# A change to a kernel

A Trainium2 kernel in raw Bass. Each change is traced through the code before it is run; then its result is given, and at the end why.

## The inputs

From the reference program:

~~~python
D_MODEL = 1024
BATCH = 1
SEQ = 4096
DEPTH = 1
N_MIXERS = 2
GRID_W = 64
N_FOURIER_GROUPS = 4
FOURIER_GROUP_DIM = D_MODEL // N_FOURIER_GROUPS
N_HEADS = 16
HEAD_DIM = D_MODEL // N_HEADS
WIN_ROWS = 8
WIN_COLS = 16
N_EXPERTS = 32
N_GROUPS = 4
EXPERTS_PER_GROUP = N_EXPERTS // N_GROUPS
TOP_K = 2
D_EXPERT = D_MODEL // 2
ROUTE_BLOCK = 256
DEEPNORM_ALPHA = (2 * DEPTH) ** 0.25
DEEPNORM_BETA = (8 * DEPTH) ** -0.25
LN_EPS = 1e-5
N_FOURIER_LAYERS = (DEPTH + N_MIXERS - 1) // N_MIXERS
N_NA_LAYERS = DEPTH // N_MIXERS
kernel_name = 'hybrid_fnet_natten_grouped_moe_deepnorm'
_drawn_inputs = setup_inputs
def setup_inputs(seed: int = 0) -> dict:
    key = jax.random.key(seed)
    ks = jax.random.split(key, 14)
    f32 = jnp.float32
    def nrm(k, shape, scale):
        return jax.random.normal(k, shape, f32) * scale
    d_inv = D_MODEL ** -0.5
    return {
        'x': nrm(ks[0], (BATCH, SEQ, D_MODEL), 1.0),
        'fourier_w_in': nrm(ks[1], (N_FOURIER_LAYERS, D_MODEL, D_MODEL), d_inv),
        'fourier_w_out': nrm(ks[2], (N_FOURIER_LAYERS, D_MODEL, D_MODEL), d_inv * DEEPNORM_BETA),
        'na_w_qkv': nrm(ks[3], (N_NA_LAYERS, D_MODEL, 3 * D_MODEL), d_inv),
        'na_rpb': nrm(ks[4], (N_NA_LAYERS, N_HEADS, 2 * WIN_ROWS - 1, 2 * WIN_COLS - 1), 0.02),
        'na_w_out': nrm(ks[5], (N_NA_LAYERS, D_MODEL, D_MODEL), d_inv * DEEPNORM_BETA),
        'router_w': nrm(ks[6], (D_MODEL, N_EXPERTS), d_inv),
        'router_b': nrm(ks[7], (N_EXPERTS,), 0.01),
        'expert_w_gate': nrm(ks[8], (DEPTH, N_EXPERTS, D_MODEL, D_EXPERT), d_inv),
        'expert_w_up': nrm(ks[9], (DEPTH, N_EXPERTS, D_MODEL, D_EXPERT), d_inv),
        'expert_w_down': nrm(ks[10], (DEPTH, N_EXPERTS, D_EXPERT, D_MODEL), D_EXPERT ** -0.5 * DEEPNORM_BETA),
        'ln_g': 1.0 + nrm(ks[11], (DEPTH, 2, D_MODEL), 0.02),
        'ln_b': nrm(ks[12], (DEPTH, 2, D_MODEL), 0.02),
    }
def setup_inputs(seed=0):
    import zlib
    import numpy as np
    out = dict(_drawn_inputs(seed))
    spreads = {}
    factors = {}
    for name, (base, spread) in spreads.items():
        noise = np.random.default_rng([zlib.crc32(name.encode()), seed]).standard_normal(out[name].shape)
        drawn = base * np.exp(spread * noise) if base else spread * noise
        out[name] = __import__('jax').numpy.asarray(drawn.astype(out[name].dtype))
    for name, factor in factors.items():
        out[name] = (out[name] * factor).astype(out[name].dtype)
    return out
~~~

## The kernel

This version passes the check below. Parts that the changes do not touch are left out, as marked.

~~~python
from contextlib import ExitStack
import numpy as np
import concourse.bass as bass
from concourse import mybir
P = 128
S, D = 4096, 1024
N2 = S // P
GROUP_DIM = 256
NG = D // GROUP_DIM
CH = D // P
HALF = 512
E, EG, EPG = 32, 4, 8
F = 512
FC = F // P
PAIRS = P // 2
GROUPS = PAIRS // 4
TILES = S // P
LANES = P // 2
UNIT, MIDDLE, NARROW = 320, 288, 256
LISTS = E + EG
CAP = 35 * P
FILL = 512
STARTS = -(-S // UNIT)
MAX_UNITS = 2 * S // UNIT + E
SLOTS = 6
PIECES, GU_PIECES = 12, 8
# ... lines 27 to 35 left out
I32 = mybir.dt.int32
# ... lines 37 to 39 left out
ds = bass.ds
# ... lines 41 to 78 left out
    before = (np.arange(P)[:, None] < np.arange(P)[None, :]) * 1.0
# ... lines 80 to 88 left out
    at, cols, off = {}, [], 0
# ... lines 90 to 96 left out
def own_wait(eng, sem, value, gate):
    eng.wait_ge(sem, value)
    eng.sem_inc(gate, 1)
PASSES = ((0, 0), (0, 1), (1, 0))
class Steps:
    def __init__(self, eng, sem):
        self.eng, self.sem, self.start, self.k = eng, sem, 0, 0
    def begin(self, start):
        self.start, self.k = start, 0
    def link(self, ins):
        self.k += 1
        ins.then_inc(self.sem, 1)
        self.eng.wait_ge(self.sem, self.start + self.k)
# ... lines 110 to 113 left out
def is_first(g, n=1):
    return isinstance(g, int) and g < n
def s2_base(g):
    if isinstance(g, int):
        return 0 if g == 0 else 4 if g == 1 else 8 * (g - 1)
    return 8 * g - 8
def tr_base(g):
    if isinstance(g, int) and g >= GROUPS - 1:
        return 8 * g if g == GROUPS - 1 else 8 * (GROUPS - 1) + 4
    return 8 * g + 4
# ... lines 124 to 127 left out
def rep_last(v, n):
    return bass.AP(v.tensor, v.offset, [list(d) for d in v.ap] + [[0, n]])
def trunk_kernel(nc, x, w_in, w_out, router_w, router_b, w_gate, w_up, w_down, ln_g, ln_b,
# ... lines 131 to 133 left out
    lists = nc.dram_tensor("token_lists", [LISTS * CAP + P, 2], I32).ap()
    acc = nc.dram_tensor("sums", [S + FILL + P, D], F32).ap()
    with ExitStack() as ctx:
        def at(name, kib, cols, dt=F32):
# ... lines 138 to 142 left out
            def take(self, name, cols, dt=F32):
                self.byte, lo = self.byte + (cols * 4 + 31) // 32 * 32, self.byte
                assert self.byte <= self.end, name
                return at(name, lo / 1024, cols, dt)
        def sem(name):
            return ctx.enter_context(nc.semaphore(name))
        A = [at("a_hi", 0, CH * D, F32R), at("a_lo", 32, CH * D, F32R)]
        B = [at("b_hi", 64, CH * D, F32R), at("b_lo", 96, CH * D, F32R)]
        A, B = ([v.rearrange("p (c n) -> p c n", c=CH) for v in w] for w in (A, B))
# ... lines 152 to 164 left out
        edge = [at("edge_hi", 176, D, F32R), at("edge_lo", 180, D, F32R)]
        edge = [v.rearrange("p (c n) -> p c n", c=CH) for v in edge]
# ... lines 167 to 173 left out
        grow = Row(192, 200)
# ... lines 175 to 194 left out
        keep = Row(200, 207.8)
        cst = keep.take("cst", consts.shape[1])
# ... lines 197 to 204 stand in the diff
        eps_c, eps2_c = eps[:, 0:1], eps[:, 1:2]
        rb = keep.take("rb", E)
        mid = keep.take("mid", CH * NG)
        lent3 = keep.take("lent3", 6, I32)
        lent_in_t, lent, pad_d = (lent3[:, 2 * i:2 * i + 2] for i in range(3))
# ... lines 210 to 220 left out
            return v
# ... lines 222 to 227 stand in the diff
        onehot = [small("onehot0", 2, E), small("onehot1", 2, E)]
        top = [small("top0", 2, EG), small("top1", 2, EG)]
        kmax, gsum, geq = (small(n, 2, EG) for n in ("kmax", "gsum", "geq"))
        gmax, gden = small("gmax", 2), small("gden", 2)
        gk, destf = small("gk", 2, 2), small("destf", 2, 3)
# ... lines 233 to 235 left out
        f1, ident, before, ones = (cview(n) for n in ("f1", "ident", "before", "ones"))
        first, firstg, ebase, ustep = (cview(n) for n in ("first", "firstg", "ebase", "ustep"))
        unit_c, expert_c = cview("unit"), cview("expert")
        zer = bass.AP(before.tensor, before.offset, [list(before.ap[0]), [0, LANES]])
# ... lines 240 to 246 stand in the diff
        rwv = rw.rearrange("p (c e) -> p c e", c=CH)
        w_in_s = w_in_t.rearrange("p (c n) -> p c n", c=CH)
# ... lines 249 to 258 left out
        xt = [v.rearrange("p (m c n) -> p m c n", m=2, c=CH) for v in xt_t]
        rows = rows_t.rearrange("p (b s d) -> p b s d", b=2, s=2)
        hT = hT_t.rearrange("p (c s n) -> p c s n", c=CH, s=2)
        xrow_s = [v.rearrange("p (d c) -> p c d", c=CH) for v in xrow]
        pairs = [ctx.enter_context(nc.psum_tensor(f"ps{i}", [P, D], F32)) for i in range(4)]
        bank = [pairs[i // 2][:, (i % 2) * HALF:(i % 2 + 1) * HALF] for i in range(8)]
# ... lines 265 to 270 stand in the diff
        psLtab = bank[4][0:1, 0:2 * P]
# ... lines 272 to 281 left out
        xj_ps, xj_ev = sem("xj_ps"), sem("xj_ev")
        q_ps, p_ps, q_ev, p_ev = (sem(n) for n in ("q_ps", "p_ps", "q_ev", "p_ev"))
        var_ok, std_ok, hg_ok, h_ok = (sem(n) for n in ("var_ok", "std_ok", "hg_ok", "h_ok"))
        h_out = [sem("h_out0"), sem("h_out1")]
        lg_ps, sg_ok, st_ps, m_ok, rk_ps, rk_ev, gate_ok, dest_ok, list_out = (
# ... lines 287 to 293 stand in the diff
        tab_ok = sem("tab_ok")
        utab_made, utab_ps = sem("utab_made"), sem("utab_ps")
        ab_ps, ab_hi, ab_lo, xl_ev = sem("ab_ps"), sem("ab_hi"), sem("ab_lo"), sem("xl_ev")
# ... lines 297 to 303 stand in the diff
        silu_ok, hid_ok, hh_ev, hl_ev, hch_ev, hcl_ev = (
            sem(n) for n in ("silu_ok", "hid_ok", "hh_ev", "hl_ev", "hch_ev", "hcl_ev"))
        y0_ps, y1_ps, yc_ps, ya_ok, yd_ok, yx_ok, yc_ok = (
            sem(n) for n in ("y0_ps", "y1_ps", "yc_ps", "ya_ok", "yd_ok", "yx_ok", "yc_ok"))
        ln2_in = sem("ln2_in")
        glist_out, lcol_made, ltab_ps, ltab_ok = (sem(n) for n in ("glist_out", "lcol_made", "ltab_ps", "ltab_ok"))
        lent_in, lrow_in, lrow_out = sem("lent_in"), sem("lrow_in"), sem("lrow_out")
        lent_ok, lvar_ok, lstd_ok, lgain_ok, lfin_ok = (
            sem(n) for n in ("lent_ok", "lvar_ok", "lstd_ok", "lgain_ok", "lfin_ok"))
        lents_in, batch_ok = sem("lents_in"), sem("batch_ok")
# ... lines 314 to 339 left out
        def ab_dst(j, part):
            return (B, A)[j // B_JOBS][part][:, j % B_JOBS // 2, j % 2 * HALF:(j % 2 + 1) * HALF]
        def s2_bank(jj):
# ... lines 343 to 348 stand in the diff
            return xt[part][:, m, 2 * jj:2 * jj + 2, :].rearrange("p c (q n) -> p c q n", q=2)
# ... lines 350 to 379 left out
        def _(sp):
# ... lines 381 to 443 left out
            def load_entries(row):
                sp.dma_start(ent_in[:, 0:2, :], lists[ds(row, NARROW), :].rearrange("(k p) w -> p k w", p=P)
                             ).then_inc(entries_in, 16)
# ... lines 447 to 453 stand in the diff
                return sp.value_load(ltab[:, ds(u, 1)], min_val=0, max_val=MAX_LN)
            def load_piece(u, e, j):
                if not is_first(u) or j >= SLOTS:
                    sp.wait_ge(wlo_ok, PIECES * u + j - SLOTS + 1)
# ... lines 458 to 468 stand in the diff
            own_wait(sp, ent_ok, 1, sp_gate)
# ... lines 470 to 476 stand in the diff
                e = unit_expert(sp, u)
                for j in range(PIECES):
                    load_piece(u, e, j)
                    if j == 0:
                        tile = ln_slot(u)
                        own_wait(sp, lent_ok, u, sp_gate)
# ... lines 483 to 499 left out
        def _(pe):
# ... lines 501 to 584 left out
            def second_stage(g, i, b):
                base_j = s2_base(g)
                pe.wait_ge(yt_in[b], 32 * i + 32)
                for jj in range(4):
                    if jj < 2 and not is_first(g, 3):
                        pe.wait_ge(xj_ev, base_j - 1 + jj)
                    elif jj == 3:
                        pe.wait_ge(xj_ev, base_j + 1)
                        pe.wait_ge(xl_ev, 4 * g + 1)
                    for c in range(2):
                        for q in range(2):
                            lo = c * 256 + q * P
                            cc = 2 * jj + c
                            mm = nc.tensor.matmul(s2_bank(jj)[:, lo:lo + P],
# ... lines 599 to 620 stand in the diff
                    for s in range(2):
# ... lines 622 to 658 stand in the diff
                nc.tensor.matmul(r2, ones, msum[:, 0], start=True, stop=False)
                nc.tensor.matmul(r2, ones, msum[:, 1], start=False, stop=True).then_inc(rk_ps, 1)
            def group(g, i, b):
                pe.wait_ge(xj_ev, s2_base(g) + 4)
                pe.wait_ge(xl_ev, 4 * g + 4)
                if is_first(g):
                    pe.wait_ge(edge_ok, 2)
                product(g, 1, psQ, B, q_ev, q_ps, edge_row=is_first(g))
                if not is_first(g, 2):
                    turn_scores(g - 2)
                product(g, 0, psP, A, p_ev, p_ps)
                if not (isinstance(g, int) and g == GROUPS - 1):
                    second_stage(g + 1, i if b == 0 else i + 1, 1 - b)
                if not is_first(g, 2):
                    ranks(g - 2)
                if not is_first(g):
                    turn_rows(g - 1, 1 - b, tr_base(g))
                    router(g - 1, tr_base(g))
            second_stage(0, 0, 0)
            group(0, 0, 0)
            group(1, 0, 1)
# ... lines 680 to 693 stand in the diff
                                      start=True, stop=True)
            mm.then_inc(utab_ps, 1)
            pe.wait_ge(lcol_made, 1)
            for k in range(2):
                mm = nc.tensor.matmul(psLtab[:, k * P:(k + 1) * P], lcol[:, k:k + 1], ident,
# ... lines 699 to 706 left out
            def turn_x(k):
                for c in range(2 * k, 2 * k + 2):
                    for t in range(2):
                        lo = (c % 2) * NARROW + t * P
                        mm = nc.tensor.transpose(psT[k % 2][:, lo:lo + P], xrow_s[t][:, c, :], ident)
                mm.then_inc(x_ps, 1)
            def turn_xc():
# ... lines 714 to 716 left out
                mm.then_inc(xc_ps, 1)
            def gate_or_up(ps, w, k, n):
                for i, (l, r) in enumerate(PASSES):
                    for c in range(CH):
                        mm = nc.tensor.matmul(ps[k % 2][:, 0:n], w[l][:, c, k * P:(k + 1) * P],
                                              mxT[r][:, c, 0:n], start=(i == c == 0),
# ... lines 723 to 728 stand in the diff
                        pe.wait_ge(silu_ok, 4 * u + k - 1)
                    gate_or_up(psG, wg, k, n).then_inc(g_ps, 1)
                pe.wait_ge(wlo_ok, PIECES * u + GU_PIECES)
# ... lines 732 to 744 left out
            def down_c(u, h):
                cols = slice(h * HALF, (h + 1) * HALF)
                for r in range(2):
                    for c in range(FC):
                        mm = nc.tensor.matmul(psY[h], hidC[:, c, :], wd[r][:, c, cols],
                                              start=(r == c == 0), stop=(r == 1 and c == FC - 1))
# ... lines 751 to 760 stand in the diff
# ... lines 761 to 794 left out
                with pe.If(wide > 0):
# ... lines 796 to 800 left out
# ... lines 801 to 818 stand in the diff
        def _(act):
            def empty(dst, src, j):
                act.wait_ge(job_ps, j + 1)
                nc.scalar.copy(dst, src).then_inc(job_act, 1)
# ... lines 823 to 836 left out
            def empty_s2(g):
                for jj in range(4):
# ... lines 839 to 841 left out
                    a.then_inc(xj_ev, 1)
            def empty_turn(base_j, g):
                for jj in range(4):
                    act.wait_ge(xj_ps, base_j + jj + 1)
# ... lines 846 to 858 stand in the diff
                if not is_first(g):
                    empty_turn(tr_base(g), g - 1)
                    scores(g - 1)
                act.wait_ge(var_ok, g + 1)
                nc.scalar.activation(lnstd[:, 0:2], lnmv[:, 0:2, 1], ACT.Sqrt, bias=eps_c).then_inc(std_ok, 1)
# ... lines 864 to 877 left out
            def split(u, j):
                act.wait_ge(wraw_in[j % SLOTS], 16 * (PIECES // SLOTS * u + j // SLOTS + 1))
                nc.scalar.copy(piece(0, j), wraw[:, j % SLOTS, :]).then_inc(whi_ok, 1)
            def turn_x(u, k):
                act.wait_ge(x_ps, 4 * u + k + 1)
                nc.scalar.copy(mxT[0][:, 2 * k:2 * k + 2, 0:NARROW],
                               psT[k % 2].rearrange("p (c n) -> p c n", c=2)).then_inc(xh_ev, 1)
# ... lines 885 to 906 left out
            def unit(u, more):
# ... lines 908 to 937 left out
                with act.If(wide > 0):
                    y_cross(u, 0)
# ... lines 940 to 956 stand in the diff
# ... lines 957 to 962 left out
        def _(dve):
            step = Steps(dve, dve_step)
            link = step.link
# ... lines 966 to 972 stand in the diff
# ... lines 973 to 1006 left out
            def empty_s2(g):
                for jj in range(4):
# ... lines 1009 to 1012 left out
                    a.then_inc(xl_ev, 1)
            def statistics(src, s):
                nc.vector.bn_stats(lnst[:, s, 0, :], src[:, 0:HALF])
# ... lines 1016 to 1028 stand in the diff
                    a = nc.vector.tensor_tensor(rows[:, b, s, :], rows[:, b, s, :], psP[:, :], ALU.add)
                a.then_inc(p_ev, 1)
                dve.wait_ge(p_ev, g + 1)
                for s in range(2):
                    a = statistics(rows[:, b, s, :], s)
                a.then_inc(var_ok, 1)
            def rows_finish(g, b):
                dve.wait_ge(var_ok, g + 1)
                for s in range(2):
                    nc.vector.scalar_tensor_tensor(rows[:, b, s, :], rows[:, b, s, :], lnmv[:, s, 0:1], lng[:, :],
                                                   ALU.subtract, ALU.mult).then_inc(hg_ok, 1)
                dve.wait_ge(std_ok, g + 1)
                link(nc.vector.reciprocal(lnrs[:, 0:2], lnstd[:, 0:2]))
                for s in range(2):
                    dve.wait_ge(hg_ok, 2 * g + s + 1)
                    nc.vector.scalar_tensor_tensor(rows[:, b, s, :], rows[:, b, s, :], lnrs[:, s:s + 1], lnb[:, :],
                                                   ALU.mult, ALU.add).then_inc(h_ok, 1)
            def grp(v):
# ... lines 1047 to 1055 stand in the diff
                    link(nc.vector.tensor_reduce(top[k], grp(cur), AX, ALU.max))
                    link(nc.vector.tensor_tensor(grp(eq), grp(cur), rep_last(top[k], EPG), ALU.is_equal))
# ... lines 1058 to 1073 left out
                for k in range(2):
# ... lines 1075 to 1099 stand in the diff
                    link(nc.vector.tensor_reduce(
                        destf[:, :, k], eq, AX, ALU.add))
# ... lines 1102 to 1109 stand in the diff
                if not is_first(g, 2):
                    step.begin(2 * ROWS_STEPS + (ROUTE_STEPS + ROWS_STEPS) * (g - 2))
                    choose(g - 2)
                if not (isinstance(g, int) and g == GROUPS - 1):
# ... lines 1114 to 1123 stand in the diff
            dve.wait_ge(edge_read, 1)
            dve.wait_ge(edge_zero, 2)
            dve.wait_ge(xl_ev, 4)
            nc.vector.tensor_copy(edge[1][:, :, 0], xt[1][:, 1, :, 0].bitcast(F32)).then_inc(edge_read, 1)
            dve.wait_ge(edge_read, 2)
            nc.vector.tensor_copy(xt[1][:, 1, :, 0], zer[:, 0:CH]).then_inc(edge_ok, 1)
            dve.wait_ge(rb_in, 32)
            dve.wait_ge(ln_in, 32)
            group(0, 0, 0)
            group(1, 1, 0)
# ... lines 1134 to 1151 stand in the diff
            link(nc.vector.tensor_scalar_max(upick, upick, 1.0))
# ... lines 1153 to 1181 left out
            def turn_x(u, k):
                dve.wait_ge(xh_ev, 4 * u + k + 1)
                nc.vector.tensor_tensor(mxT[1][:, 2 * k:2 * k + 2, 0:NARROW],
                                        psT[k % 2].rearrange("p (c n) -> p c n", c=2),
                                        mxT[0][:, 2 * k:2 * k + 2, 0:NARROW].bitcast(F32),
                                        ALU.subtract).then_inc(xlo_ev, 1)
# ... lines 1188 to 1266 left out
            def unit(u, more):
# ... lines 1268 to 1304 left out
                with dve.If(wide > 0):
                    y_c(u, 0)
# ... lines 1307 to 1318 stand in the diff
            dve.wait_ge(ln2_in, 32)
# ... lines 1320 to 1345 left out
        def _(pool):
# ... lines 1347 to 1354 left out
            def fetch(g, i, b):
# ... lines 1356 to 1358 left out
                nc.gpsimd.tensor_copy(rowg[:, 2 * b:2 * b + 2], rowix[:, ds(2 * g, 2)]
                                      ).then_inc(rowg_ok, 1)
                own_wait(pool, rowg_ok, g + 1, pool_gate)
                for s in range(2):
                    pool.indirect_dma_start(
# ... lines 1364 to 1376 stand in the diff
                own_wait(pool, dest_ok, g + 1, pool_gate)
                for k in range(3):
# ... lines 1379 to 1386 stand in the diff
                    for dst in (hd, acc):
                        pool.indirect_dma_start(
                            dst, bass.IndirectOffsetOnAxis(ap=rowg[:, 2 * b + s:2 * b + s + 1], axis=0),
                            rows[:, b, s, :], None).then_inc(h_out[b], 16)
            def group(g, b, i):
# ... lines 1392 to 1403 stand in the diff
            pool.wait_ge(pad_out, 80)
# ... lines 1405 to 1408 left out
            with pool.Fori(1, GROUPS // 2 - 1) as i:
                for b in range(2):
# ... lines 1411 to 1425 stand in the diff
                    ).then_inc(xrow_in, 16)
# ... lines 1427 to 1432 stand in the diff
            def gathered(u):
# ... lines 1434 to 1439 stand in the diff
                                        yrow[t], None, compute_op=ALU.add).then_inc(done, 16)
            def turned(u):
                pool.wait_ge(x_ps, 4 * u + 4)
                own_wait(pool, xc_ps, u + 1, pool_gate)
            def ln_gather(u):
                if not is_first(u):
                    own_wait(pool, lrow_out, 16 * u, pool_gate)
                own_wait(pool, lent_in, 16 * u + 16, pool_gate)
                nc.gpsimd.tensor_copy(lent, lent_in_t).then_inc(lent_ok, 1)
                own_wait(pool, lent_ok, u + 1, pool_gate)
                pool.indirect_dma_start(lnrow, None, acc, bass.IndirectOffsetOnAxis(ap=lent[:, 0:1], axis=0)
                                        ).then_inc(lrow_in, 16)
# ... lines 1452 to 1455 left out
            def unit(u, ahead):
# ... lines 1457 to 1470 left out
                if ahead:
                    nc.gpsimd.tensor_copy(ent_now, ent_next).then_inc(entc_ok, 1)
                    own_wait(pool, entc_ok, u + 2, pool_gate)
                    ln_store(u + 1)
                if ahead == 2:
                    gathered(u + 2)
# ... lines 1477 to 1482 stand in the diff
            gathered(0)
            nc.gpsimd.tensor_copy(ent_now, ent_in).then_inc(ent_ok, 1)
            own_wait(pool, ent_ok, 1, entc_ok)
# ... lines 1486 to 1488 left out
            gather_c(1)
# ... lines 1490 to 1496 stand in the diff
            second_last = before_last(pool)
# ... lines 1498 to 1501 left out
            own_wait(pool, lrow_out, 16 * second_last + 32, pool_gate)
# ... lines 1503 to 1538 left out
~~~

## The check

Each version is built for the chip and then run in the instruction-level simulator with its race detector on. The run must end, and the outputs must be finite and agree with the reference within bounds. A version can fail by a data race, a semaphore race, a deadlock, NaN or inf, wrong values, a read of memory that it has not written, or a refusal by the build. The simulator fills memory that was never written with NaN and refuses most reads of bytes that still belong to an earlier tile. The race detector takes semaphore waits and drains, with what follows from them, as order. Queue order serves between TensorE's matmuls and transposes, except in the row-tile case below; on another engine it does not order a compute instruction's write after an earlier compute instruction's read, whatever the distance. It also counts as data races, when nothing orders them, two engines on one PSUM bank and 32-partition quadrant, reads included; two matmuls from different row tiles of one tiling mode into one bank and quadrant; and two Pool instructions in which different Q7 cores both read or both write the same 16 partitions, the cores being counted from each operand's start partition. A wait on an engine's compute instruction covers its earlier compute instructions. Most reads of SBUF or PSUM bytes last written under another tensor's name are refused, padding included.

## Change 1, to the kernel above

~~~diff
--- before.py
+++ after.py
@@ -197,8 +197,6 @@
         rowix = keep.take("rowix", TILES, I32)
         base = keep.take("base", LISTS)
         utab = keep.take("utab", 5 * LANES + 3, I32)[0:1, :]
-        desti = keep.take("desti", 6, I32)
-        payg = keep.take("payg", 12, I32)
         ent_t = [keep.take(n, 6, I32) for n in ("ent_in", "ent_next", "ent_now")]
         rowg = keep.take("rowg", 4, I32)
         eps = keep.take("eps", 2)
@@ -222,6 +220,8 @@
         lnst, lnmv = small("lnst", LB, 2, 6), small("lnmv", LB, 2)
         ln_cols = small("ln_cols", 3 * LB)
         lnstd, lnrs, lnsh = (ln_cols[:, LB * i:LB * i + LB] for i in range(3))
+        desti = [grow.take(f"desti{b}", 6, I32) for b in range(2)]
+        payg = [grow.take(f"payg{b}", 12, I32) for b in range(2)]
         scT = grow.take("scT", 2 * P)[0:E, :]
         sc, sel, sel2, eq = (small(n, 2, E) for n in ("sc", "sel", "sel2", "eq"))
         rank, msum = (small(n, 2, LISTS) for n in ("rank", "msum"))
@@ -240,7 +240,7 @@
         cs = cview("cs").rearrange("p (m k n) -> p m k n", m=2, k=2)
         alt = cview("alt").rearrange("p (g n) -> p g n", g=NG)
         m2t = m2s[:, :].rearrange("p (b q n) -> p b q n", b=2, q=2)
-        paygv = payg[:, :].rearrange("p (s k w) -> p s k w", s=2, k=3)
+        paygv = [v.rearrange("p (s k w) -> p s k w", s=2, k=3) for v in payg]
         lents = lents_t.rearrange("p (b w) -> p b w", w=2)
         ent = [v.rearrange("p (k w) -> p k w", w=2) for v in ent_t]
         ent_in, ent_next, ent_now = ent
@@ -265,6 +265,7 @@
         psP, psQ = pairs[0], pairs[1]
         psX = bank[4], bank[5], bank[7]
         psL, psS, psR = bank[6][0:E, 0:2 * P], bank[6][:, 2 * P:2 * P + 2 * E], bank[6][:, 3 * P:]
+        psL2, psS2, psR2 = bank[4][0:E, 0:2 * P], bank[4][:, 2 * P:2 * P + 2 * E], bank[4][:, 3 * P:]
         psG, psU = (bank[0], bank[1]), (bank[2], bank[3])
         psY, psT = (bank[4], bank[5]), (bank[6], bank[7])
         psTab = bank[0][0:1, 0:4 * P]
@@ -287,7 +288,7 @@
             sem(n) for n in ("lg_ps", "sg_ok", "st_ps", "m_ok", "rk_ps", "rk_ev", "gate_ok", "dest_ok",
                              "list_out"))
         pad_made, pad_out = sem("pad_made"), sem("pad_out")
-        ln_in, rowg_ok, payg_ok, made = (sem(n) for n in ("ln_in", "rowg_ok", "payg_ok", "made"))
+        ln_in, rowg_ok, payg_ok = (sem(n) for n in ("ln_in", "rowg_ok", "payg_ok"))
         dve_step = sem("dve_step")
         dve_gate, pool_gate, pe_gate = sem("dve_gate"), sem("pool_gate"), sem("pe_gate")
         edge_ok, edge_read, edge_zero = sem("edge_ok"), sem("edge_read"), sem("edge_zero")
@@ -297,7 +298,8 @@
         wraw_in = [sem(f"wraw_in{n}") for n in range(SLOTS)]
         whi_ok, wlo_ok = sem("whi_ok"), sem("wlo_ok")
         sp_gate = sem("sp_gate")
-        entries_in, ent_ok, entc_ok = sem("entries_in"), sem("ent_ok"), sem("entc_ok")
+        entries_in, entries_c_in, ent_ok, entc_ok = (
+            sem(n) for n in ("entries_in", "entries_c_in", "ent_ok", "entc_ok"))
         xrow_in, xcrow_in, y_out, yc_out = (sem(n) for n in ("xrow_in", "xcrow_in", "y_out", "yc_out"))
         g_ps, u_ps, x_ps, xc_ps, xh_ev, xch_ev, xlo_ev, xclo_ev = (
             sem(n) for n in ("g_ps", "u_ps", "x_ps", "xc_ps", "xh_ev", "xch_ev", "xlo_ev", "xclo_ev"))
@@ -343,6 +345,8 @@
             return psX[jj % 3]
         def turn_bank(jj):
             return psX[(jj + 4) % 3]
+        def last_bank(jj):
+            return psX[1 + jj % 2]
         def s2_src(jj):
             return s2_bank(jj).rearrange("p (c q m n) -> p c q m n", c=2, q=2, m=2)
         def s2_dst(part, m, jj):
@@ -447,7 +451,7 @@
                 for h in range(2):
                     sp.dma_start(ent_in[h * LANES:(h + 1) * LANES, 2:3, :],
                                  lists[ds(row + NARROW, LANES), :].rearrange("(k p) w -> p k w", p=LANES)
-                                 ).then_inc(entries_in, 16)
+                                 ).then_inc(entries_c_in, 16)
             def load_ln_tile(m):
                 sp.dma_start(lent_in_t, lists[ds(ln_start(sp, m), P), :]).then_inc(lent_in, 16)
             def ln_slot(u):
@@ -458,11 +462,14 @@
                 w, h = (wg_v, wu_v, wd_v)[j // 4], j % 4
                 sp.dma_start(wraw[:, j % SLOTS:j % SLOTS + 1, :], w[:, ds(e, 1), h, :]
                              ).then_inc(wraw_in[j % SLOTS], 16)
+            sp.wait_ge(pad_out, 80)
+            sp.dma_start(lent_in_t, lists[E * CAP:E * CAP + P, :]).then_inc(lent_in, 16)
             sp.wait_ge(q_ps, GROUPS)
             for j in range(SLOTS):
                 load_piece(0, 0, j)
             sp.wait_ge(list_out, 64 * GROUPS)
             load_entries(0)
+            own_wait(sp, xrow_in, 32, sp_gate)
             for j in range(SLOTS, PIECES):
                 load_piece(0, 0, j)
             sp.wait_ge(tab_ok, 1)
@@ -470,7 +477,6 @@
             load_entries(unit_row(sp, 1))
             sp.dma_start(lng2, bcast(ln_g[1], P)).then_inc(ln2_in, 16)
             sp.dma_start(lnb2, bcast(ln_b[1], P)).then_inc(ln2_in, 16)
-            sp.dma_start(lent_in_t, lists[E * CAP:E * CAP + P, :]).then_inc(lent_in, 16)
             sp.wait_ge(ltab_ok, 1)
             own_wait(sp, glist_out, 32 * GROUPS, sp_gate)
             def load_unit(u, more):
@@ -599,22 +605,24 @@
                                                   yt[:, b, q, cc * P:(cc + 1) * P],
                                                   m2t[:, b, q, :], start=True, stop=True)
                     mm.then_inc(xj_ps, 1)
+            def product_half(ps, m, w, h, edge_row=False):
+                cols = slice(h * HALF, (h + 1) * HALF)
+                if edge_row:
+                    for n, (l, r) in enumerate(PASSES):
+                        for c in range(CH):
+                            nc.tensor.matmul(ps[:, cols], edge[l][:, c, :], A[r][:, c, cols],
+                                             start=(n == 0 and c == 0), stop=False)
+                for n, (l, r) in enumerate(PASSES):
+                    for c in range(CH):
+                        mm = nc.tensor.matmul(ps[:, cols], xt[l][:, m, c, :], w[r][:, c, cols],
+                                              start=(n == 0 and c == 0 and not edge_row),
+                                              stop=(n == 2 and c == CH - 1))
+                return mm
             def product(g, m, ps, w, free, done, edge_row=False):
                 if not is_first(g):
                     pe.wait_ge(free, g)
-                for h in range(2):
-                    cols = slice(h * HALF, (h + 1) * HALF)
-                    if edge_row:
-                        for n, (l, r) in enumerate(PASSES):
-                            for c in range(CH):
-                                nc.tensor.matmul(ps[:, cols], edge[l][:, c, :], A[r][:, c, cols],
-                                                 start=(n == 0 and c == 0), stop=False)
-                    for n, (l, r) in enumerate(PASSES):
-                        for c in range(CH):
-                            mm = nc.tensor.matmul(ps[:, cols], xt[l][:, m, c, :], w[r][:, c, cols],
-                                                  start=(n == 0 and c == 0 and not edge_row),
-                                                  stop=(n == 2 and c == CH - 1))
-                mm.then_inc(done, 1)
+                product_half(ps, m, w, 0, edge_row)
+                product_half(ps, m, w, 1, edge_row).then_inc(done, 1)
             def turn_rows(g, b, base_j):
                 last = isinstance(g, int) and g >= GROUPS - 2
                 for hh in range(2):
@@ -622,37 +630,39 @@
                         jj = 2 * hh + s
                         if hh == 0:
                             pe.wait_ge(h_ok, 2 * g + 1 + s)
-                        if jj < 3:
-                            pe.wait_ge(xj_ev, base_j if last and jj == 0 else base_j - 2 + jj)
-                            if not last:
-                                pe.wait_ge(xl_ev, 4 * g + 10 + jj)
+                        if last:
+                            pe.wait_ge(xj_ev, base_j + max(jj - 1, 0))
+                        elif jj < 3:
+                            pe.wait_ge(xj_ev, base_j - 2 + jj)
+                            pe.wait_ge(xl_ev, 4 * g + 10 + jj)
                         else:
                             pe.wait_ge(xj_ev, base_j + 1)
+                        dst = (last_bank if last else turn_bank)(jj)
                         for c in range(4):
                             cc = 4 * hh + c
-                            mm = nc.tensor.transpose(turn_bank(jj)[:, c * P:(c + 1) * P],
+                            mm = nc.tensor.transpose(dst[:, c * P:(c + 1) * P],
                                                      rows[:, b, s, cc * P:(cc + 1) * P], ident)
                         mm.then_inc(xj_ps, 1)
-            def router(g, base_j):
+            def router(g, base_j, dst=psL):
                 if is_first(g):
                     pe.wait_ge(rb_in, 32)
-                else:
-                    pe.wait_ge(rk_ev, g)
+                elif dst is psL:
+                    pe.wait_ge(rk_ev, g - 1 if isinstance(g, int) and g == GROUPS - 1 else g)
                 for c in range(CH):
                     if c % 4 == 0:
                         pe.wait_ge(xj_ev, base_j + 2 + c // 2)
-                    mm = nc.tensor.matmul(psL, rwv[:, c, :], hT[:, c, :, :].rearrange("p s n -> p (s n)"),
+                    mm = nc.tensor.matmul(dst, rwv[:, c, :], hT[:, c, :, :].rearrange("p s n -> p (s n)"),
                                           start=(c == 0), stop=(c == CH - 1))
                 mm.then_inc(lg_ps, 1)
-            def turn_scores(g):
+            def turn_scores(g, dst=psS):
                 own_wait(pe, sg_ok, g + 1, pe_gate)
                 for s in range(2):
-                    mm = nc.tensor.transpose(psS[:, s * E:(s + 1) * E], scT[:, s * P:(s + 1) * P],
+                    mm = nc.tensor.transpose(dst[:, s * E:(s + 1) * E], scT[:, s * P:(s + 1) * P],
                                              ident[0:E, 0:E])
                 mm.then_inc(st_ps, 1)
-            def ranks(g):
+            def ranks(g, dst=psR):
                 pe.wait_ge(m_ok, g + 1)
-                r0, r1, r2 = (psR[:, i * LISTS:(i + 1) * LISTS] for i in range(3))
+                r0, r1, r2 = (dst[:, i * LISTS:(i + 1) * LISTS] for i in range(3))
                 nc.tensor.matmul(r0, before, msum[:, 0], start=True, stop=True)
                 nc.tensor.matmul(r1, before, msum[:, 1], start=True, stop=False)
                 nc.tensor.matmul(r1, ones, msum[:, 0], start=False, stop=True)
@@ -680,14 +690,24 @@
             with pe.Fori(1, GROUPS // 2 - 1) as i:
                 for b in range(2):
                     group(2 * i + b, i, b)
-            for b in range(2):
-                group(GROUPS - 2 + b, GROUPS // 2 - 1, b)
-            turn_scores(GROUPS - 2)
-            ranks(GROUPS - 2)
-            turn_rows(GROUPS - 1, 1, tr_base(GROUPS))
-            router(GROUPS - 1, tr_base(GROUPS))
-            turn_scores(GROUPS - 1)
-            ranks(GROUPS - 1)
+            g = GROUPS - 1
+            group(g - 1, GROUPS // 2 - 1, 0)
+            pe.wait_ge(xj_ev, s2_base(g) + 4)
+            pe.wait_ge(xl_ev, 4 * g + 4)
+            product(g, 1, psQ, B, q_ev, q_ps)
+            turn_scores(g - 2)
+            turn_rows(g - 1, 0, tr_base(g))
+            router(g - 1, tr_base(g), psL2)
+            ranks(g - 2)
+            pe.wait_ge(p_ev, g)
+            product_half(psP, 0, A, 0)
+            turn_scores(g - 1, psS2)
+            product_half(psP, 0, A, 1).then_inc(p_ps, 1)
+            ranks(g - 1, psR2)
+            turn_rows(g, 1, tr_base(GROUPS))
+            router(g, tr_base(GROUPS))
+            turn_scores(g)
+            ranks(g)
             pe.wait_ge(utab_made, 1)
             for k, col in enumerate((0, 1, 2, 6)):
                 mm = nc.tensor.matmul(psTab[:, k * P:(k + 1) * P], ucol[:, col:col + 1], ident,
@@ -723,6 +743,10 @@
                                               stop=(i == 2 and c == CH - 1))
                 return mm
             def first_products(u, n):
+                pe.wait_ge(xh_ev, 4 * u + 4)
+                pe.wait_ge(xlo_ev, 4 * u + 4)
+                pe.wait_ge(xch_ev, u + 1)
+                pe.wait_ge(xclo_ev, u + 1)
                 pe.wait_ge(wlo_ok, PIECES * u + 4)
                 for k in range(FC):
                     if k >= 2:
@@ -751,10 +775,6 @@
                 mm.then_inc(yc_ps, 1)
             def unit(u, more):
                 wide = unit_wide(pe, u)
-                pe.wait_ge(xh_ev, 4 * u + 4)
-                pe.wait_ge(xlo_ev, 4 * u + 4)
-                pe.wait_ge(xch_ev, u + 1)
-                pe.wait_ge(xclo_ev, u + 1)
                 full = unit_full(pe, u)
                 with pe.If(wide > 0):
                     with pe.If(full > 0):
@@ -801,18 +821,21 @@
                     down_c(u, 1)
                 with pe.Else():
                     pe.sem_inc(yc_ps, 2)
-            pe.wait_ge(xrow_in, 32)
-            turn_x(0)
-            turn_x(1)
-            for k in (2, 3):
-                pe.wait_ge(xlo_ev, k - 1)
-                turn_x(k)
-            pe.wait_ge(xlo_ev, 3)
+            def turn_first():
+                pe.wait_ge(xrow_in, 32)
+                turn_x(0)
+                turn_x(1)
+                for k in (2, 3):
+                    pe.wait_ge(xlo_ev, k - 1)
+                    turn_x(k)
             wide0 = unit_wide(pe, 0)
             with pe.If(wide0 > 0):
+                turn_first()
+                pe.wait_ge(xlo_ev, 3)
                 pe.wait_ge(xcrow_in, 16)
                 turn_xc()
             with pe.Else():
+                turn_first()
                 pe.sem_inc(xc_ps, 1)
             all_units(pe, unit)
         @block.scalar
@@ -846,13 +869,16 @@
                     if jj == 0 and not is_first(g):
                         act.wait_ge(lg_ps, g)
                     hh = jj // 2
+                    last = isinstance(g, int) and g >= GROUPS - 2
+                    src = (last_bank if last else turn_bank)(jj)
                     nc.scalar.copy(hT[:, 4 * hh:4 * hh + 4, jj % 2, :],
-                                   turn_bank(jj).rearrange("p (c n) -> p c n", c=4)).then_inc(xj_ev, 1)
+                                   src.rearrange("p (c n) -> p c n", c=4)).then_inc(xj_ev, 1)
             def scores(g):
                 act.wait_ge(lg_ps, g + 1)
                 if not is_first(g):
                     act.wait_ge(st_ps, g)
-                nc.scalar.activation(scT, psL, ACT.Sigmoid).then_inc(sg_ok, 1)
+                src = psL2 if isinstance(g, int) and g == GROUPS - 2 else psL
+                nc.scalar.activation(scT, src, ACT.Sigmoid).then_inc(sg_ok, 1)
             def group(g, b, last=False):
                 if not last:
                     empty_s2(g + 1)
@@ -940,17 +966,19 @@
                     y_cross(u, 1)
                 with act.Else():
                     act.sem_inc(yx_ok, 2)
+            for j in range(4):
+                split(0, j)
             empty_turn(tr_base(GROUPS), GROUPS - 1)
             scores(GROUPS - 1)
-            for j in range(4):
+            act.wait_ge(p_ps, GROUPS)
+            for j in range(4, SLOTS):
                 split(0, j)
-            act.wait_ge(p_ps, GROUPS)
-            for j in range(4, GU_PIECES):
-                split(0, j)
+            act.wait_ge(tab_ok, 1)
             for k in range(4):
                 turn_x(0, k)
-            act.wait_ge(tab_ok, 1)
             take_xc(0)
+            for j in range(SLOTS, GU_PIECES):
+                split(0, j)
             all_units(act, unit)
             def deviation(t, b):
                 act.wait_ge(fn_ok, t + 1)
@@ -966,7 +994,6 @@
             nc.vector.memset(eps_c, EPS)
             nc.vector.memset(eps2_c, EPS / ALPHA ** 2)
             nc.vector.memset(base[:, :], 0.0)
-            nc.vector.memset(payg.bitcast(F32), 0.0).then_inc(made, 1)
             dve.wait_ge(pad_made, 3)
             nc.vector.tensor_scalar(padl[0], padl[0], FILL - 1, S, ALU.bitwise_and, ALU.bitwise_or
                                     ).then_inc(pad_made, 1)
@@ -1016,13 +1043,14 @@
                 link(nc.vector.bn_stats(lnst[:, s, 1, :], src[:, HALF:D]))
                 dve.sem_inc(dve_gate, 1)
                 return nc.vector.bn_aggr(lnmv[:, s, :], lnst[:, s].rearrange("p h w -> p (h w)"))
-            def rows_ready(g, b, i):
+            def rows_cross(g, b, i):
                 dve.wait_ge(q_ps, g + 1)
                 dve.wait_ge(rows_in[b], 32 * i + 32)
                 nc.vector.scalar_tensor_tensor(rows[:, b, 0, :], rows[:, b, 0, :], ALPHA,
                                                psQ[:, :], ALU.mult, ALU.add)
                 nc.vector.scalar_tensor_tensor(rows[:, b, 1, :], rows[:, b, 1, :], ALPHA,
                                                psQ[:, :], ALU.mult, ALU.subtract).then_inc(q_ev, 1)
+            def rows_ready(g, b):
                 dve.wait_ge(p_ps, g + 1)
                 dve.wait_ge(q_ev, g + 1)
                 for s in range(2):
@@ -1047,9 +1075,9 @@
                 return v.rearrange("p s (g j) -> p s g j", j=EPG)
             first_g = bass.AP(first.tensor, first.offset,
                               [list(first.ap[0]), [0, 2], [EPG, EG], [1, EPG]])
-            def choose(g):
+            def choose(g, src=psS):
                 dve.wait_ge(st_ps, g + 1)
-                link(nc.vector.tensor_copy(sc.rearrange("p s e -> p (s e)"), psS))
+                link(nc.vector.tensor_copy(sc.rearrange("p s e -> p (s e)"), src))
                 link(nc.vector.tensor_tensor(sel, sc, rep_mid(rb[:, :], 2), ALU.add))
                 cur = sel
                 for k in range(2):
@@ -1075,25 +1103,26 @@
                     link(nc.vector.tensor_tensor(grp(onehot[k]), grp(onehot[k]),
                                                  rep_last(msum[:, :, E:LISTS], EPG), ALU.mult))
                 nc.vector.tensor_tensor(msum[:, :, 0:E], onehot[0], onehot[1], ALU.add).then_inc(m_ok, 1)
-            def take_ranks(g):
+            def take_ranks(g, src=psR):
                 dve.wait_ge(rk_ps, g + 1)
                 link(nc.vector.tensor_tensor(
-                    rank, psR[:, 0:2 * LISTS].rearrange("p (s e) -> p s e", s=2),
+                    rank, src[:, 0:2 * LISTS].rearrange("p (s e) -> p s e", s=2),
                     rep_mid(base[:, :], 2), ALU.add))
-                nc.vector.tensor_tensor(base[:, :], base[:, :], psR[:, 2 * LISTS:3 * LISTS],
+                nc.vector.tensor_tensor(base[:, :], base[:, :], src[:, 2 * LISTS:3 * LISTS],
                                         ALU.add).then_inc(rk_ev, 1)
                 dve.wait_ge(rk_ev, g + 1)
                 link(nc.vector.tensor_tensor(rank, rank, rep_mid(ebase, 2), ALU.add))
-            def place(g):
+            def place(g, b):
                 for k in range(2):
                     link(nc.vector.tensor_tensor(eq, sc, onehot[k], ALU.mult))
                     link(nc.vector.tensor_reduce(gk[:, :, k], eq, AX, ALU.add))
                 link(nc.vector.tensor_tensor(gden, gk[:, :, 0], gk[:, :, 1], ALU.add))
                 link(nc.vector.tensor_scalar(gden, gden, ALPHA, None, ALU.mult))
                 link(nc.vector.reciprocal(gden, gden))
+                free = g - 1 if isinstance(g, int) else g
                 if not is_first(g):
-                    dve.wait_ge(list_out, 64 * g)
-                nc.vector.tensor_tensor(paygv[:, :, 0:2, 1].bitcast(F32), gk, rep_last(gden, 2),
+                    dve.wait_ge(list_out, 64 * free)
+                nc.vector.tensor_tensor(paygv[b][:, :, 0:2, 1].bitcast(F32), gk, rep_last(gden, 2),
                                         ALU.mult).then_inc(gate_ok, 1)
                 for k in range(2):
                     link(nc.vector.tensor_tensor(eq, rank[:, :, 0:E], onehot[k], ALU.mult))
@@ -1102,8 +1131,8 @@
                 link(nc.vector.tensor_tensor(geq, rank[:, :, E:LISTS], msum[:, :, E:LISTS], ALU.mult))
                 link(nc.vector.tensor_reduce(destf[:, :, 2], geq, AX, ALU.add))
                 if not is_first(g):
-                    dve.wait_ge(glist_out, 32 * g)
-                nc.vector.tensor_copy(desti[:, :], destf.rearrange("p s k -> p (s k)")).then_inc(dest_ok, 1)
+                    dve.wait_ge(glist_out, 32 * free)
+                nc.vector.tensor_copy(desti[b], destf.rearrange("p s k -> p (s k)")).then_inc(dest_ok, 1)
                 dve.wait_ge(dest_ok, g + 1)
             ROWS_STEPS, ROUTE_STEPS = 3, 36
             def group(g, b, i):
@@ -1114,10 +1143,11 @@
                     empty_s2(g + 1)
                 if not is_first(g, 2):
                     take_ranks(g - 2)
-                rows_ready(g, b, i)
+                rows_cross(g, b, i)
+                rows_ready(g, b)
                 rows_finish(g, b)
                 if not is_first(g, 2):
-                    place(g - 2)
+                    place(g - 2, b)
                 if not is_first(g, 2):
                     assert step.k == ROUTE_STEPS + ROWS_STEPS, step.k
             empty_s2(0)
@@ -1134,18 +1164,27 @@
             with dve.Fori(1, GROUPS // 2 - 1) as i:
                 for b in range(2):
                     group(2 * i + b, b, i)
-            for b in range(2):
-                group(GROUPS - 2 + b, b, GROUPS // 2 - 1)
+            g = GROUPS - 1
+            group(g - 1, 0, GROUPS // 2 - 1)
             def split(u, j):
                 dve.wait_ge(whi_ok, PIECES * u + j + 1)
                 nc.vector.tensor_tensor(piece(1, j), wraw[:, j % SLOTS, :], piece(0, j).bitcast(F32),
                                         ALU.subtract).then_inc(wlo_ok, 1)
-            for g in (GROUPS - 2, GROUPS - 1):
-                choose(g)
-                take_ranks(g)
-                place(g)
+            step.begin(2 * ROWS_STEPS + (ROUTE_STEPS + ROWS_STEPS) * (g - 2))
+            rows_cross(g, 1, GROUPS // 2 - 1)
+            choose(g - 2)
+            take_ranks(g - 2)
+            place(g - 2, 1)
+            choose(g - 1, psS2)
+            rows_ready(g, 1)
+            rows_finish(g, 1)
+            take_ranks(g - 1, psR2)
+            place(g - 1, 0)
             for j in range(2):
                 split(0, j)
+            choose(g)
+            take_ranks(g)
+            place(g, 1)
             link(nc.vector.tensor_tensor(
                 cmp, rep_last(base[:, 0:E], STARTS), rep_mid(ustep, E), ALU.is_gt))
             link(nc.vector.tensor_reduce(upick, cmp, AX, ALU.add))
@@ -1307,12 +1346,14 @@
                     y_c(u, 1)
                 with dve.Else():
                     dve.sem_inc(yc_ok, 2)
-            for j in range(2, GU_PIECES):
+            for j in range(2, SLOTS):
                 split(0, j)
             ln_tiles()
             for k in range(4):
                 turn_x(0, k)
             take_xc(0)
+            for j in range(SLOTS, GU_PIECES):
+                split(0, j)
             ln_table()
             dve.sem_inc(yd_ok, 2)
             dve.sem_inc(yc_ok, 2)
@@ -1364,13 +1405,14 @@
                         rows[:, b, s, :], None, x,
                         bass.IndirectOffsetOnAxis(ap=rowg[:, 2 * b + s:2 * b + s + 1], axis=0)
                     ).then_inc(rows_in[b], 16)
-            def list_tokens(g):
+            def list_tokens(g, b):
+                free = g - 1 if isinstance(g, int) else g
                 if not is_first(g):
-                    pool.wait_ge(list_out, 64 * g)
-                    own_wait(pool, glist_out, 32 * g, pool_gate)
-                nc.gpsimd.tensor_copy(paygv[:, :, 0:2, 0], rep_last(rowix[:, ds(2 * g, 2)], 2)
+                    pool.wait_ge(list_out, 64 * free)
+                    own_wait(pool, glist_out, 32 * free, pool_gate)
+                nc.gpsimd.tensor_copy(paygv[b][:, :, 0:2, 0], rep_last(rowix[:, ds(2 * g, 2)], 2)
                                       ).then_inc(payg_ok, 1)
-                nc.gpsimd.tensor_copy(paygv[:, :, 2, :], rep_last(rowix[:, ds(2 * g, 2)], 2)
+                nc.gpsimd.tensor_copy(paygv[b][:, :, 2, :], rep_last(rowix[:, ds(2 * g, 2)], 2)
                                       ).then_inc(payg_ok, 1)
                 pool.wait_ge(payg_ok, 2 * g + 2)
                 pool.wait_ge(gate_ok, g + 1)
@@ -1379,8 +1421,8 @@
                     for s in range(2):
                         j = 3 * s + k
                         pool.indirect_dma_start(
-                            lists, bass.IndirectOffsetOnAxis(ap=desti[:, j:j + 1], axis=0),
-                            payg[:, 2 * j:2 * j + 2], None).then_inc(list_out if k < 2 else glist_out, 16)
+                            lists, bass.IndirectOffsetOnAxis(ap=desti[b][:, j:j + 1], axis=0),
+                            payg[b][:, 2 * j:2 * j + 2], None).then_inc(list_out if k < 2 else glist_out, 16)
             def store_h(g, b):
                 own_wait(pool, h_ok, 2 * g + 2, pool_gate)
                 for s in range(2):
@@ -1392,12 +1434,9 @@
                 last = isinstance(g, int) and g == GROUPS - 1
                 if not (is_first(g) or last):
                     fetch(g + 1, i if b == 0 else i + 1, 1 - b)
-                if last:
-                    store_h(g, b)
                 if not is_first(g, 2):
-                    list_tokens(g - 2)
-                if not last:
-                    store_h(g, b)
+                    list_tokens(g - 2, b)
+                store_h(g, b)
             pool.wait_ge(ix_in, 16)
             pool.wait_ge(ab_ps, AB_JOBS)
             pool.wait_ge(ln_in, 32)
@@ -1411,15 +1450,15 @@
                     group(2 * i + b, b, i)
             for b in range(2):
                 group(GROUPS - 2 + b, b, GROUPS // 2 - 1)
-            list_tokens(GROUPS - 2)
-            list_tokens(GROUPS - 1)
+            list_tokens(GROUPS - 2, 0)
+            list_tokens(GROUPS - 1, 1)
             pool.wait_ge(p_ps, GROUPS)
             for b in range(2):
                 pool.wait_ge(h_out[b], 64 * (GROUPS // 2))
             pool.wait_ge(xj_ps, tr_base(GROUPS) + 4)
             pool.wait_ge(lg_ps, GROUPS)
             def gather(u):
-                own_wait(pool, entries_in, 48 * u + 48, pool_gate)
+                own_wait(pool, entries_in, 16 * u + 16, pool_gate)
                 for t in range(2):
                     pool.indirect_dma_start(
                         xrow[t], None, hd, bass.IndirectOffsetOnAxis(ap=ent_in[:, t, 0:1], axis=0)
@@ -1427,6 +1466,7 @@
             def gather_c(u):
                 wide = unit_wide(pool, u)
                 with pool.If(wide > 0):
+                    own_wait(pool, entries_c_in, 32 * u + 32, pool_gate)
                     pool.indirect_dma_start(
                         xrow[2], None, hd, bass.IndirectOffsetOnAxis(ap=ent_in[0:LANES, 2, 0:1], axis=0)
                     ).then_inc(xcrow_in, 16)
@@ -1434,6 +1474,7 @@
                 wide = unit_wide(pool, u)
                 with pool.If(wide > 0):
                     own_wait(pool, xcrow_in, 16 * wides_to(pool, u), pool_gate)
+                own_wait(pool, entries_c_in, 32 * u + 32, pool_gate)
                 own_wait(pool, xrow_in, 32 * u + 32, pool_gate)
             def scatter(t, n, done):
                 pool.indirect_dma_start(acc, bass.IndirectOffsetOnAxis(ap=ent_now[0:n, t, 0:1], axis=0),
@@ -1477,6 +1518,7 @@
                     nc.gpsimd.tensor_copy(ent_next, ent_in).then_inc(ent_ok, 1)
                     own_wait(pool, ent_ok, u + 3, pool_gate)
                     ln_gather(u + 2)
+            ln_gather(0)
             gather(0)
             pool.wait_ge(tab_ok, 1)
             gather_c(0)
@@ -1490,7 +1532,6 @@
             gathered(1)
             nc.gpsimd.tensor_copy(ent_next, ent_in).then_inc(ent_ok, 1)
             own_wait(pool, ent_ok, 2, pool_gate)
-            ln_gather(0)
             pool.sem_inc(batch_ok, 1)
             ln_store(0)
             ln_gather(1)
~~~

### Trace

1. The diff, hunk by hunk:
 - `desti` and `payg` leave `keep`; two copies of each go to `grow` (2 × (32 + 64) bytes). `paygv` becomes a pair.
 - `psL2`, `psS2`, `psR2` are views of bank 4. `made` goes; `entries_c_in` is new. `last_bank` alternates banks 5 and 7.
 - SP: third entry column on `entries_c_in`; the `lent_in_t` load moves up behind `pad_out`; `xrow_in` wait before pieces 6 to 11.
 - PE: `product_half`; `turn_rows` and `router` waits; last two groups written out; input waits move into `first_products`; `turn_first` enters both arms.
 - ACT: sources of `empty_turn` and `scores`; split order.
 - DVE: payload memset removed; `rows_cross` split off; `place` takes `b` and a `free` count; tail reordered.
 - Pool: `list_tokens` takes `b` and `free`; tail order of `store_h`; `ln_gather(0)` moves up; `entries_c_in` waits.

2. Does removing the memset leave payload words unwritten? Pool writes word 0 of k = 0, 1 and both words of k = 2; DVE writes word 1 of k = 0, 1 before `gate_ok`. All 12 words are written, and Pool waits for `payg_ok`, `gate_ok` and `dest_ok` before its DMAs. That closes.

3. PE tail banks, with GROUPS = 16 and g = 15. `s2_base(15)` = 112, so `second_stage(15)` takes `xj_ps` 113 to 116; turn 13 has base 116, turn 14 base 120, turn 15 base 124. `turn_rows(14)` waits for `xj_ev` 120, 120, 121, 122 on banks 5, 7, 5, 7: each reuse follows its emptying. Turn 15 waits for 124, 124, 125, 126. ACT's `empty_turn` picks `last_bank` for the same g >= 14. The counts agree.

4. Can bank 4 collide? Turn 13 used it at jj = 2, emptied at `xj_ev` 119; `router(14)` comes after 122. `turn_scores(14, psS2)` waits for `sg_ok` 15, after ACT read `psL2`. `ranks(14, psR2)` waits for `m_ok` 15, which follows DVE's copy of `psS2`. `psLtab` waits for `lcol_made`, later on DVE. Bank 4 is ordered.

5. Bank 6 without the old `rk_ev` 15 wait: `router(15)` waits for `rk_ev` 14, so `take_ranks(13)` has read `psR`; groups 14's ranks lie in bank 4. `scores(15)` overwrites `scT` after `st_ps` 15. This closes.

6. Does the tail deadlock? `choose(14)` needs `st_ps` 15, which PE posts between the halves of the P product after `p_ev` 15 and `sg_ok` 15. ACT reaches `scores(14)` before waiting for `var_ok` 16. `rows_ready(15)` then needs `p_ps` 16, and PE posts it without waiting on DVE. No cycle.

7. Step counts: `step.begin(6 + 39 * 13)` equals where group 14 ended (6 + 39·12 + 39). `rows_finish` and `statistics` still contribute 3 links. It agrees.

8. ACT's early `split(0, 0..3)`: could it overwrite weights that P still reads? ACT's group 15 waited for `var_ok` 16, which DVE posts after `p_ps` 16. Ordered after the product. The placement of `piece` is left out.

9. First-unit order: SP's pieces 6 to 11 wait for `xrow_in` 32 and `wlo_ok` 1 to 6. ACT does splits 4 and 5 before `tab_ok`; DVE does 2 to 5 before `ln_tiles`. `gather(0)` needs only `entries_in` 16 from a load issued earlier. No cycle appears.

10. `ln_gather(0)` early: `lent_in` 16 is posted after `pad_out` 80, and `lent` is written by Pool's copy first. Where `lnrow` lies and the padding rows' contents are in left-out lines.

11. Now the double buffer's reuse: `free = g - 1 if isinstance(g, int) else g`. In the loop g is not an int, so `list_tokens(11)`, Pool's last trip (group 13), waits for `list_out` 64·11 = 704: groups 0 to 10 have landed. It then issues four `list_out` DMAs (16 each, up to 768) and two `glist_out` DMAs from `payg[1]` and `desti[1]`.

12. Python-int tail. `list_tokens(12, 0)`: free = 11, so it waits for 704, already reached, and 352 on `glist_out`. It issues its DMAs from buffer 0 while group 11's may still be in flight. After this, `list_out` can rise to 832 from two groups outstanding at once.

13. `list_tokens(13, 1)`: free = 12, so it waits for `list_out` 64·12 = 768, meant to say that group 11 has released buffer 1. Which increments can make 704 into 768? Group 11 offers 64 and group 12 offers 64, both outstanding. For instance 48 from group 11 and 16 from group 12 satisfy it with one DMA of group 11 still reading `payg[1]`. Does Pool queue order settle it? The Trainium skill's DMA page says nothing orders DMAs across the 16 engines and that two DMAs in flight sharing a semaphore let a threshold pass before the earlier has landed; it asks for one semaphore per in-flight slot. `rows_in[b]` and `h_out[b]` have that; `list_out` and `glist_out` do not.

14. Is there another wait in between that proves group 11 done? Pool's group 14 has `store_h(14)` on `h_ok`, and group 15 has only `list_tokens(13)` first. DVE's `place(13, 1)` uses the same `list_out` 768 and `glist_out` 384 thresholds before writing `paygv[1]` and `desti[1]`. SP's full count, 64·16, comes later. Nothing closes it. The waits of `list_tokens(14)` and `(15)` repeat the pattern, at 832 and 896. The data consequence is a write of buffer 1 under an unfinished DMA read.

15. Weighing: the PSUM and step changes hold. The shared-count waits in the tail are ambiguous on every schedule in which Pool issues group 12 without having proved group 11 complete, and the code never proves it. The detector is expected to report a wait that different increments can meet; the ensuing payload race is the second possibility.

Verdict before the run: it fails with a semaphore race (chance of passing: 13 in 100).

### Result

The version failed with a semaphore race.

~~~text
SemaphoreRace: Pool (I-7254) waits for semaphore $141 list_out >= 832, which can be met by Pool (I-7181) (incremented it to 784), Pool (I-7184) (incremented it to 800), Pool (I-7187) (incremented it to 816), Pool (I-7190) (incremented it to 832) and also by Pool (I-7222) (incremented it to 848), Pool (I-7225) (incremented it to 864), Pool (I-7228) (incremented it to 880), Pool (I-7231) (incremented it to 896): on hardware the wait may pass after either.
~~~

## Trying a fix

Step 14 names this wait: `list_tokens(14, 0)` has `free` 13, threshold 64·13 = 832. Increments 784 to 832 are group 12's, 848 to 896 group 13's. Pool must prove group g - 1 complete before issuing group g, on `list_out` and `glist_out`; the refill waits may stay.

~~~diff
--- before.py
+++ after.py
@@ -1417,4 +1417,7 @@
                 pool.wait_ge(payg_ok, 2 * g + 2)
                 pool.wait_ge(gate_ok, g + 1)
+                if isinstance(g, int):
+                    pool.wait_ge(list_out, 64 * g)
+                    pool.wait_ge(glist_out, 32 * g)
                 own_wait(pool, dest_ok, g + 1, pool_gate)
                 for k in range(3):
~~~

Group g's increments now follow Pool's full counts 64·g and 32·g, hence also those counted by the `free` waits of Pool and DVE at 64·(g - 1) and 32·(g - 1). Those waits then prove group g - 2 complete, and its buffer free. The new waits need only DMAs already issued, so no cycle arises. A different fault in the first unit's reordered start may still be hidden. Chance of passing: 77 in 100.

The patched version passed the check.

The pass confirms that the added full-count waits remove the race and that the reordered start hid no further fault the check finds; the patched version was not run on a chip. The patch cures the fault with more order than needed: "Pool must prove group g - 1 complete" holds only while one semaphore serves both buffers. It gives up the tail's overlap of two groups' DMAs and keeps the early refill of the other buffer. The `glist_out` line was not tested alone.

## Why change 1 failed

A later increment is harmless to a wait for at least a count when it is ordered after the wait, or after the increments that the wait counted. The Trainium skill's DMA page gives the hazard: DMAs in flight that share a semaphore can fill each other's count. Before the change, Pool waited for `64 * g` and `32 * g` before it issued group g. A chip would be exposed too, as that page describes stale data from such a shared count.

The trace in hindsight. Steps 11 to 14 decided it. The named example, 768 in `list_tokens(13, 1)`, was not the wait reported; step 14 also lists the one that was. Why 768 went unreported the message does not say. Pool's group 14 runs `fetch(15, ...)` before `list_tokens(12, 0)`, and step 14's list of Pool waits leaves it out. That call refills `rows[1]`, which `store_h(13)` reads through DMAs issued after group 11's, and its waits are in left-out lines. They likely order group 12's increments after group 11's. So the overlap in step 12, the example in step 13, "Nothing closes it" and step 15's "the code never proves it" are not shown for group 11; for group 12 no such fetch comes before group 13 is issued. The payload race of step 14 could follow only from a wait met by the wrong increments: in the patched version the `free` counts do prove that the buffer's previous group has landed. Steps 8 and 10 rested partly on left-out lines; the check reports nothing there.

To carry over. When a single buffer becomes two and the reuse wait is relaxed by one group, check whether two groups' DMAs can now be in flight on one semaphore; if so, give each buffer its own, or, before issuing the next group, wait for the full count or for something that can only follow it.
